# A change to a kernel

A Trainium2 kernel in raw Bass. Each change is traced through the code before it is run; then its result is given, and at the end why.

## The inputs

From the reference program:

~~~python
D_MODEL = 2048
BATCH = 1
SEQ = 256
DEPTH = 2
N_DIFF_HEADS = 4
DIFF_HEAD_DIM = 128
DIFF_V_DIM = 2 * DIFF_HEAD_DIM
N_DIFF_MAPS = 2 * N_DIFF_HEADS
Q_BLOCK = 128
N_RET_HEADS = 4
RET_KEY_DIM = 256
RET_V_DIM = 256
RET_CHUNK = 128
ROPE_BASE = 10000.0
NUM_BUCKETS = 32
MAX_DISTANCE = 128
POOL_WINDOWS = (2, 4, 8, 16)
N_POOL_GROUPS = 4
POOL_GROUP_DIM = D_MODEL // N_POOL_GROUPS
D_FF = 5632
CONV_WIDTH = 3
EPS = 1e-6
NEG_INF = -1e30
DIFF_QK_WIDTH = N_DIFF_HEADS * 2 * DIFF_HEAD_DIM
DIFF_V_WIDTH = N_DIFF_HEADS * DIFF_V_DIM
RET_QK_WIDTH = N_RET_HEADS * RET_KEY_DIM
RET_V_WIDTH = N_RET_HEADS * RET_V_DIM
IN_SPLITS = (DIFF_QK_WIDTH, DIFF_QK_WIDTH, DIFF_V_WIDTH,
             RET_QK_WIDTH, RET_QK_WIDTH, RET_V_WIDTH, RET_V_WIDTH)
IN_WIDTH = sum(IN_SPLITS)
MIX_WIDTH = DIFF_V_WIDTH + RET_V_WIDTH
N_PAR_LAYERS = (DEPTH + 1) // 2
N_POOL_LAYERS = DEPTH // 2
kernel_name = "hybrid_diffattn_retention_pool_convffn"
_drawn_inputs = setup_inputs
def setup_inputs(seed: int = 0) -> dict:
    key = jax.random.key(seed)
    ks = jax.random.split(key, 20)
    f32 = jnp.float32
    nrm = lambda k, shape, s: jax.random.normal(k, shape, f32) * s
    return {
        "x": nrm(ks[0], (BATCH, SEQ, D_MODEL), 1.0),
        "rel_bias": nrm(ks[1], (NUM_BUCKETS, N_DIFF_MAPS), 0.5),
        "mix_norm": 1.0 + nrm(ks[2], (DEPTH, D_MODEL), 0.02),
        "ffn_norm": 1.0 + nrm(ks[3], (DEPTH, D_MODEL), 0.02),
        "final_norm": 1.0 + nrm(ks[4], (D_MODEL,), 0.02),
        "w_in": nrm(ks[5], (N_PAR_LAYERS, D_MODEL, IN_WIDTH), D_MODEL ** -0.5),
        "w_out": nrm(ks[6], (N_PAR_LAYERS, MIX_WIDTH, D_MODEL), MIX_WIDTH ** -0.5),
        "lam_q1": nrm(ks[7], (N_PAR_LAYERS, DIFF_HEAD_DIM), 0.1),
        "lam_k1": nrm(ks[8], (N_PAR_LAYERS, DIFF_HEAD_DIM), 0.1),
        "lam_q2": nrm(ks[9], (N_PAR_LAYERS, DIFF_HEAD_DIM), 0.1),
        "lam_k2": nrm(ks[10], (N_PAR_LAYERS, DIFF_HEAD_DIM), 0.1),
        "diff_subln": 1.0 + nrm(ks[11], (N_PAR_LAYERS, DIFF_V_DIM), 0.02),
        "pool_w": nrm(ks[12], (N_POOL_LAYERS, N_POOL_GROUPS, POOL_GROUP_DIM, POOL_GROUP_DIM), POOL_GROUP_DIM ** -0.5),
        "pool_scale": 1.0 + nrm(ks[13], (N_POOL_LAYERS, D_MODEL), 0.02),
        "w_up": nrm(ks[14], (DEPTH, D_MODEL, 2 * D_FF), D_MODEL ** -0.5),
        "conv_w": nrm(ks[15], (DEPTH, CONV_WIDTH, 2 * D_FF), CONV_WIDTH ** -0.5),
        "conv_b": nrm(ks[16], (DEPTH, 2 * D_FF), 0.01),
        "w_down": nrm(ks[17], (DEPTH, D_FF, D_MODEL), D_FF ** -0.5),
    }
def setup_inputs(seed=0):
    import zlib
    import numpy as np
    out = dict(_drawn_inputs(seed))
    spreads = {}
    factors = {'ffn_norm': 3.319,
     'final_norm': 2.865,
     'lam_k1': 3.146,
     'lam_q2': 3.07,
     'diff_subln': 5.341,
     'pool_scale': 4.934,
     'conv_b': 6.905}
    for name, (base, spread) in spreads.items():
        noise = np.random.default_rng([zlib.crc32(name.encode()), seed]).standard_normal(out[name].shape)
        drawn = base * np.exp(spread * noise) if base else spread * noise
        out[name] = __import__('jax').numpy.asarray(drawn.astype(out[name].dtype))
    for name, factor in factors.items():
        out[name] = (out[name] * factor).astype(out[name].dtype)
    return out
~~~

## The kernel

This version passes the check below. Parts that the changes do not touch are left out, as marked.

~~~python
import math
from contextlib import ExitStack
import concourse.bass as bass
from concourse import mybir
ALU = mybir.AluOpType
ACT = mybir.ActivationFunctionType
AX = mybir.AxisListType
F32 = mybir.dt.float32
F32R = mybir.dt.float32r
P = 128
EPS = 1e-6
LAM_INIT = 0.8 - 0.6 * math.exp(-0.3 * 0)
# ... lines 13 to 15 left out
KT = 4
def trunk_kernel(nc, xT, rel_bias, norm_g, w_in, w_out, lam, subln, pool_w, pool_scale,
                 w_up, conv, w_down, bucket_onehot, rot_cos, rot_sin, decay, pool_matrix, ident_in, flip_in, outT):
    D, S = xT.shape
    DT = D // P
    DEPTH = w_up.shape[0]
    FF = w_down.shape[1]
    FT = FF // P
    COLS = KT * P
    PAIRS = FF // COLS
    DN_UNITS = FF // COLS
    DN_GROUPS = D // COLS
# ... lines 28 to 41 left out
    ACC_AT = {a[2]: i for i, a in enumerate(ACCS)}
# ... lines 43 to 47 left out
    U_UP = [U_OUT + 16, 0]
    U_DN = [U_UP[0] + 8 * PAIRS, 0]
    U_POOL = U_DN[0] + DN_UNITS * DN_GROUPS
    U_UP[1] = U_POOL + 4
    U_DN[1] = U_UP[1] + 8 * PAIRS
    G_OUT = ACC_OUT[-1]
    G_UP = [G_OUT + 4, 0]
    G_DN = [G_UP[0] + 2 * PAIRS, 0]
    G_POOL = G_DN[0] + DN_GROUPS
    G_UP[1] = G_POOL + 4
    G_DN[1] = G_UP[1] + 2 * PAIRS
    DN_USES = [(DN_UNITS - s + RAW_SLOTS - 1) // RAW_SLOTS for s in range(RAW_SLOTS)]
# ... lines 60 to 63 left out
    R_POOL = [n + DN_GROUPS * m for n, m in zip(R_DN[0], DN_USES)]
# ... lines 65 to 84 left out
    TURN = 32
    TAIL = 3
# ... lines 87 to 89 left out
    with ctx:
# ... lines 91 to 99 left out
        sqt = sb("sqt", [P, 4, S])
# ... lines 101 to 153 left out
        ps = ctx.enter_context(nc.psum_tensor("ps", [P, 8, 512], F32))
        def sem(name):
            return ctx.enter_context(nc.semaphore(name))
# ... lines 157 to 165 left out
        w_used = sem("w_used")
# ... lines 167 to 200 left out
        head_kept = sem("head_kept")
        squares_hi = sem("squares_hi")
        squares_lo = sem("squares_lo")
        ones_rounded = sem("ones_rounded")
        ssq_mm = sem("ssq_mm")
        ssq_kept = sem("ssq_kept")
        head_rms = sem("head_rms")
        head_rstd = sem("head_rstd")
        gated_r = sem("gated_r")
        ret_normed = sem("ret_normed")
        mix_f32 = sem("mix_f32")
        mix_hi = sem("mix_hi")
        mix_lo = sem("mix_lo")
        x_half = sem("x_half")
        m_turned = sem("m_turned")
        m_first = sem("m_first")
        m_in = [sem(f"m_in{i}") for i in range(4)]
        x_turned = sem("x_turned")
        half_in = sem("half_in")
        rows_turned = sem("rows_turned")
        quad_there = [sem(f"quad_there{i}") for i in range(4)]
        half_sum = sem("half_sum")
        u_ready = sem("u_ready")
        rows_sent = sem("rows_sent")
        first_turned = sem("first_turned")
        first_there = [sem(f"first_there{i}") for i in range(4)]
        v_there = [sem(f"v_there{i}") for i in range(4)]
        rows_out = sem("rows_out")
        quad_in = [sem(f"quad_in{i}") for i in range(4)]
        y0 = sem("y0")
        y1 = sem("y1")
        y2 = sem("y2")
        silu_done = sem("silu_done")
        gated = sem("gated")
        act_hi = sem("act_hi")
        act_lo = sem("act_lo")
        z_ready = sem("z_ready")
        pooled_mm = sem("pooled_mm")
        weighted = sem("weighted")
        x_rows = sem("x_rows")
        x_there = [sem(f"x_there{i}") for i in range(4)]
# ... lines 242 to 247 stand in the diff
        token_rstd = sem("token_rstd")
        rstd_mm = sem("rstd_mm")
        rstd_copied = sem("rstd_copied")
        scaler = sem("scaler")
        columns_mm = sem("columns_mm")
        columns_out = sem("columns_out")
        out_ready = sem("out_ready")
        out_pool = sem("out_pool")
        out_done = sem("out_done")
        turned_u = sqt[:, :, :].rearrange("p q e -> p (q e)")
        quads_u = sqacc[:, :, :].rearrange("p q e -> p (q e)")
        turned_f = heads[:, 0:4, :].rearrange("p q e -> p (q e)")
        quads_f = heads[:, 4:8, :].rearrange("p q e -> p (q e)")
        turned_v = yv[:, :, :].rearrange("p q e -> p (q e)")
        quads_v = yg[:, :, :].rearrange("p q e -> p (q e)")
        turned_m = qb[0][:, :, :].rearrange("p q e -> p (q e)")
        quads_m = qb[1][:, :, :].rearrange("p q e -> p (q e)")
        x_turned_rows = yv[:, :, :].rearrange("p q e -> p (q e)")
        x_tok = x[:, 12:16, :].rearrange("p q e -> p (q e)")
        y_tok = u[:, :, :].rearrange("p (t k) s -> p t (k s)", t=2)
        LAST_BANK = 4 - 4 * ((G_DN[1] + 3) % 2)
        token = [slice(t * P, (t + 1) * P) for t in range(2)]
        RSTD_BANKS = ((5 - LAST_BANK, 3 + LAST_BANK),
                      (2 + LAST_BANK, 4 - LAST_BANK))
        def tail_weights(i):
            if i == TAIL - 1:
                return hi, lo
            return h[:, 8 * i:8 * i + KT, :], h[:, 8 * i + KT:8 * i + 2 * KT, :]
        rstd_b = rstd[:, 0:S]
        rstd_2 = rstd_b.unsqueeze(1).to_broadcast([P, 2, S])
        rstd_4 = rstd_b.unsqueeze(1).to_broadcast([P, 4, S])
        def acc_banks(i):
            return ps[:, 2 * (i % 2):2 * (i % 2) + 2, :]
        def by_block(view):
            return view.rearrange("p t (b s) -> p t b s", b=2)
        def mirrored(view):
            return by_block(view)[:, :, :, ::-1]
        def acc_out(i):
            G, t, _, _ = ACCS[i]
            return gate[:, 4 * (G - 12) + t:4 * (G - 12) + t + 2, :]
        def wide_bank(G):
            return 4 - 4 * (G % 2)
# ... lines 290 to 295 left out
        def _(sp):
# ... lines 297 to 304 left out
            def send_rows(rows, there=None, fetched=0):
# ... lines 306 to 308 left out
                sp.dma_start(row_store, rows).then_inc(rows_sent, 16)
# ... lines 310 to 384 left out
            for l in range(DEPTH):
# ... lines 386 to 402 left out
                def down_unit(g, j):
                    unit(wdn, KT * j, bass.ds(g * COLS, COLS), U_DN[l], j % 4,
                         g * (DN_UNITS * KT) + free_at(U_DN[l], j))
                if l == 1:
                    for g in range(2):
                        for j in range(DN_UNITS):
                            down_unit(g, j)
                            if g == 1 and j == 4:
                                sp.wait_ge(x_rows, 1)
                                for b in range(4):
                                    for q in range(4):
                                        sp.dma_start(x_tok[b * TURN:(b + 1) * TURN, q * S:(q + 1) * S],
                                                     x_turned_rows[q * TURN:(q + 1) * TURN, b * S:(b + 1) * S]
                                                     ).then_inc(x_there[b], 16)
                with sp.Fori(2 * l, DN_GROUPS) as g:
                    for j in range(DN_UNITS):
# ... lines 419 to 422 left out
                sp.dma_start(out_k[:, 4 * g:4 * g + 4, token[t]], src).then_inc(out_done, 16)
            for t in range(2):
                sp.wait_ge(out_ready, 2 * t + 1)
                rows_out_of(t, 0)
                sp.wait_ge(out_ready, 2 * t + 2)
                rows_out_of(t, 1)
                sp.wait_ge(out_pool, t + 1)
                rows_out_of(t, 2)
            sp.wait_ge(out_done, 16 * 7)
        @block.tensor
        def _(pe):
            def wide_unit(n, base, bank, first, last, moving, ready=None, in_rows=None):
                for kt in range(KT):
                    pe.wait_ge(lo_done, base + KT * n + kt + 1)
                    if ready is not None:
                        ready(kt)
                    mv = moving(kt)
                    def wide(m):
                        pe.matmul(ps[:, bank + m, :], hi[:, kt, m * P:(m + 1) * P], mv, start=first and kt == 0,
                                  stop=False, skip_group_check=True)
                    def narrow(m):
                        return pe.matmul(ps[:, bank + m, S:2 * S], lo[:, kt, m * P:(m + 1) * P], mv[:, 0:S],
                                         start=False, stop=last and kt == KT - 1, skip_group_check=True)
                    if in_rows is None or kt in in_rows:
                        for row in (0, 2):
                            wide(row)
                            wide(row + 1)
                            narrow(row)
                            mm = narrow(row + 1)
                    else:
                        for m in range(4):
                            wide(m)
                            mm = narrow(m)
                    mm.then_inc(w_used, 1)
            def opening(j):
                return (0, 3) if j == 0 else ()
            def base_sums(bank):
                pe.wait_ge(sq_added, SQ_BASE[5])
                pe.wait_ge(evacuated, G_DN[1] + 3)
                for t in range(2):
                    mm = pe.matmul(ps[:, bank, t:t + 1], sqacc[:, 0, token[t]], ones[:, 0:1], start=t == 0, stop=True,
                                   skip_group_check=True)
# ... lines 465 to 470 stand in the diff
                            base_sums(bank)
                        for kt in range(KT):
                            if not t:
                                pe.wait_ge(lo_done, KT * (n + i) + kt + 1)
                            k = KT * (DN_UNITS - TAIL + i) + kt
                            xh, xl = act[:, k, t * P:(t + 1) * P], act[:, k, S + t * P:S + (t + 1) * P]
                            pe.matmul(acc[:, t, :], xh, w_high[:, kt, :], start=False, stop=False, skip_group_check=True)
                            pe.matmul(acc[:, t, :], xh, w_low[:, kt, :], start=False, stop=False, skip_group_check=True)
                            mm = pe.matmul(acc[:, t, :], xl, w_high[:, kt, :], start=False,
                                           stop=i == TAIL - 1 and kt == KT - 1, skip_group_check=True)
                            if t and (i, kt) == NORM_AT:
                                spread_rstd(0)
                    mm.then_inc(tail_mm, 1)
                turn_columns(0, bank + 2)
                spread_rstd(1)
                turn_columns(1, bank + 2)
            def spread_rstd(t):
                pe.wait_ge(token_rstd, t + 1)
                for b in RSTD_BANKS[t]:
# ... lines 490 to 495 stand in the diff
                                   start=m == 0, stop=True, skip_group_check=True)
                mm.then_inc(columns_mm, 1)
            def half_unit(n, acc, first, last, j, ready):
                for kt in range(KT):
                    pe.wait_ge(lo_done, KT * n + kt + 1)
                    ready(kt)
                    for a in range(2):
                        mv = h[:, 8 * j + 2 * kt + a, :]
                        for m in range(2):
                            c = slice(a * HALF + m * P, a * HALF + (m + 1) * P)
                            pe.matmul(acc[:, m, :], hi[:, kt, c], mv, start=first and kt == 0 and a == 0, stop=False,
                                      skip_group_check=True)
                        for m in range(2):
                            c = slice(a * HALF + m * P, a * HALF + (m + 1) * P)
                            mm = pe.matmul(acc[:, m, S:2 * S], lo[:, kt, c], mv[:, 0:S], start=False,
                                           stop=last and kt == KT - 1 and a == 1, skip_group_check=True)
                    mm.then_inc(w_used, 1)
            def first_unit(n, acc):
                for kt in range(KT):
                    t = KT * n + kt
                    pe.wait_ge(hi_done, t + 1)
                    pe.wait_ge(h_hi, t + 1)
                    for b in range(2):
                        pe.matmul(acc[:, b, :], h[:, t, b * P:(b + 1) * P], hi[:, kt, :], start=t == 0, stop=False,
                                  skip_group_check=True)
                    pe.wait_ge(lo_done, t + 1)
                    for b in range(2):
                        pe.matmul(acc[:, b, :], h[:, t, b * P:(b + 1) * P], lo[:, kt, :], start=False, stop=False,
                                  skip_group_check=True)
                    pe.wait_ge(h_lo, t + 1)
                    for b in range(2):
                        mm = pe.matmul(acc[:, b, :], h[:, t, S + b * P:S + (b + 1) * P], hi[:, kt, :], start=False,
                                       stop=n == 3 and kt == KT - 1, skip_group_check=True)
                    mm.then_inc(w_used, 1)
            def token_unit(n, acc, first, last, j, ready=None, src=h, base=0):
                for kt in range(KT):
                    pe.wait_ge(lo_done, base + KT * n + kt + 1)
                    if ready is not None:
                        ready(kt)
                    for t in range(2):
                        xh = src[:, KT * j + kt, t * P:(t + 1) * P]
                        xl = src[:, KT * j + kt, S + t * P:S + (t + 1) * P]
# ... lines 538 to 542 left out
                    mm.then_inc(w_used, 1)
# ... lines 544 to 569 left out
            def attend(a):
# ... lines 571 to 576 left out
                rows = amT[:, :].rearrange("p (b c s) -> p c b s", b=4, c=3)[:, :, ::-1, ::-1]
                for t in range(2):
                    c = slice((a % 2) * HEAD_V + t * P, (a % 2) * HEAD_V + (t + 1) * P)
                    o = ps[:, 7, t * S:(t + 1) * S]
                    pe.matmul(o[:, 0:P], v[:, 0, c], rows[:, 2], start=t == 0, stop=True,
                              skip_group_check=True)
                    pe.matmul(o[:, P:2 * P], v[:, 0, c], rows[:, 0], start=False, stop=False, skip_group_check=True)
                    mm = pe.matmul(o[:, P:2 * P], v[:, 1, c], rows[:, 1], start=False, stop=True,
# ... lines 585 to 663 left out
            for g in range(4):
                G = G_OUT + g
# ... lines 666 to 669 left out
                for j in range(4):
                    def mixed_tile(kt, j=j):
                        pe.wait_ge(mix_lo, (KT * j + kt) // 2 + 1)
                    if g < 2:
                        token_unit(U_OUT + 4 * g + j, ps[:, wide_bank(G):wide_bank(G) + 2, :], j == 0, j == 3, j,
                                   mixed_tile if g == 0 else None, mixed)
                    else:
                        wide_unit(U_OUT + 4 * g + j, 0, wide_bank(G), j == 0, j == 3, lambda kt: mixed[:, KT * j + kt, :],
                                  None, opening(j))
            for l in range(DEPTH):
# ... lines 680 to 708 left out
                def up(i, first):
                    for gt in range(2):
                        G = G_UP[l] + gt
                        pe.wait_ge(evacuated, i * 2 + G - (2 if first and gt == 0 and l == 1 else 1))
                        for j in range(UP_UNITS):
                            def split(kt):
                                pe.wait_ge(h_lo, H_BASE[2 * l + 1] + KT * j + kt + 1)
                            token_unit(U_UP[l] + 4 * gt + j, ps[:, wide_bank(G):wide_bank(G) + 2, :], j == 0,
# ... lines 717 to 719 left out
                            if first and gt == 1 and j == 0:
                                sum_squares(2 * l + 1, wide_bank(G_UP[l]) + 3)
# ... lines 722 to 725 left out
                for g in range(DN_GROUPS):
                    G = G_DN[l] + g
                    pe.wait_ge(evacuated, G - 1)
                    for j in range(DN_UNITS):
                        n, whole = U_DN[l] + DN_UNITS * g + j, j == DN_UNITS - 1
                        pe.wait_ge(act_lo, l * PAIRS + j + 1)
                        if l == 1 and g == DN_GROUPS - 1 and j == DN_UNITS - TAIL:
                            pe.wait_ge(act_lo, (l + 1) * PAIRS)
                            tail_units(n, ps[:, wide_bank(G):wide_bank(G) + 2, :], wide_bank(G + 1))
                            break
                        if l == 1 or g < DN_GROUPS - 1:
                            token_unit(n, ps[:, wide_bank(G):wide_bank(G) + 2, :], j == 0, whole, j, None, act)
                        else:
                            wide_unit(n, 0, wide_bank(G), j == 0, whole, lambda kt: act[:, KT * j + kt, :], None, opening(j))
        @block.scalar
        def _(sc_e):
            a_ = nc.scalar
            def w_hi(n, base, slot, uses, between=None, out=hi, behind=1):
                sc_e.wait_ge(raw_full[slot], uses)
                for kt in range(KT):
                    if n:
                        sc_e.wait_ge(w_used, base + KT * (n - behind) + (kt + 1 if out is hi else 0))
                    a_.activation(out[:, kt, :], raw[:, slot, kt, :], ACT.Copy).then_inc(hi_done, 1)
                    if between is not None:
                        between(kt)
            def h_one(g, m, gain):
                t = g * 4 + m
                a_.activation(h[:, t, 0:S], x[:, t, :], ACT.Copy, scale=gains[:, gain, t:t + 1]).then_inc(h_hi, 1)
# ... lines 754 to 768 left out
            def square(n, g):
# ... lines 770 to 773 left out
                dst = sqt if g else sqacc
                a_.activation(dst[:, :, :], x[:, 4 * g:4 * g + 4, :], ACT.Square).then_inc(sq_ready, 1)
            def root(n, bank):
                sc_e.wait_ge(norm_sum, n + 1)
                w = NORM_COLS[n]
                a_.activation(rms[:, w], ps[:, bank, w], ACT.Sqrt, scale=1.0 / D, bias=eps[:, :]).then_inc(rms_done, 1)
            def exps(a):
                sc_e.wait_ge(negmaxed, a + 1)
                for b, cols in enumerate((slice(0, S), slice(S, S + P))):
                    for m in range(2):
                        i = 2 * b + m
                        a_.activation(sc[:, m, cols], sc[:, m, cols], ACT.Exp, bias=negmx[:, i:i + 1],
                                      accum_out=den[:, i:i + 1]).then_inc(exped, 1)
            def keep_head(n):
# ... lines 788 to 791 left out
                a_.activation(heads[:, 2 * i:2 * i + 2, :], ps[:, 7, :].rearrange("p (t s) -> p t s", t=2),
# ... lines 793 to 795 left out
                a_.activation(sqo[:, :, :], ps[:, 7, :].rearrange("p (t s) -> p t s", t=2),
                              ACT.Square).then_inc(head_kept, 1)
            def round_squares(n):
# ... lines 799 to 801 left out
                a_.activation(sq_hi[:, :], sqo[:, 0, :], ACT.Copy).then_inc(squares_hi, 1)
            def head_root(lo_h, hi_h):
                sc_e.wait_ge(ssq_kept, hi_h)
                c = slice(lo_h % 4, lo_h % 4 + hi_h - lo_h)
                a_.activation(ssq[:, c, :], ssq[:, c, :], ACT.Sqrt, scale=1.0 / HEAD_V, bias=eps[:, :]).then_inc(head_rms, 1)
            def first_half_in(i):
                _, _, n, units = ACCS[i]
                sc_e.wait_ge(w_used, KT * (n + units))
                a_.activation(acc_out(i), acc_banks(i)[:, :, 0:S], ACT.Copy).then_inc(half_in, 1)
            def ret_gate(g):
                sc_e.wait_ge(evacuated, G_OUT - 1 + g)
                a_.activation(gate[:, 4 * g:4 * g + 4, :], gate[:, 4 * g:4 * g + 4, :], ACT.Silu).then_inc(gated_r, 1)
            def mixed_hi(n):
                sc_e.wait_ge(mix_f32, 2 * (n + 1))
                a_.activation(mixed[:, 2 * n:2 * n + 2, 0:S], mt[:, :, :], ACT.Copy).then_inc(mix_hi, 1)
# ... lines 817 to 819 left out
            a_.activation(spare[:, :], eps[:, :], ACT.Copy)
            for n in range(2):
                for kt in range(KT):
# ... lines 823 to 826 left out
                    if n:
                        sc_e.wait_ge(w_used, kt + 1)
                    a_.activation(hi[:, kt, :], raw[:, n, kt, :], ACT.Copy).then_inc(hi_done, 1)
# ... lines 830 to 833 left out
            for n in range(2, 4):
                sc_e.wait_ge(x_in[n], 16)
                for kt in range(KT):
                    h_one(n, kt, 0)
                    sc_e.wait_ge(w_piece(n, kt), 16)
                    sc_e.wait_ge(w_used, KT * (n - 1) + kt + 1)
                    a_.activation(hi[:, kt, :], raw[:, n, kt, :], ACT.Copy).then_inc(hi_done, 1)
            def beside_hi(n):
                def between(kt):
# ... lines 843 to 856 left out
                    if n in (8, 33, 54):
                        a_.activation(spare[:, :], eps[:, :], ACT.Exp if n == 8 else ACT.Sqrt if n == 33 else ACT.Silu)
                    if n == 9:
                        sc_e.wait_ge(lam_sum, 1)
                        a_.activation(lamp[:, 2:4], ps[:, 5, 0:2], ACT.Exp).then_inc(lam_exp, 1)
# ... lines 862 to 865 left out
            for n in range(4, U_OUT):
# ... lines 867 to 873 left out
                if n == 7:
                    root(0, 7)
                    sc_e.wait_ge(strip_mm, 1)
                    a_.activation(strip, ps[0:BD, 4, 0:SPAN], ACT.Copy).then_inc(strip_sb, 1)
# ... lines 878 to 918 left out
            def conv0(q, i, l, gt, ms=range(4)):
                y = yg if gt else yv
                sc_e.wait_ge(u_ready, q + 1)
                for m in ms:
                    t = i * 4 + gt * FT + m
                    a_.activation(y[:, m, :], u[:, m, :], ACT.Identity, scale=cw[:, l, bass.ds(t, 1), 2],
# ... lines 925 to 935 left out
            def silu(q):
                sc_e.wait_ge(y2, q * 4 + 4)
                a_.activation(yg[:, :, :], yg[:, :, :], ACT.Silu).then_inc(silu_done, 1)
            def act_hi_pair(p, i):
                sc_e.wait_ge(gated, p + 1)
                a_.activation(act[:, bass.ds(i * 4, 4), 0:S], yg[:, :, :], ACT.Copy).then_inc(act_hi, 1)
            sc_e.wait_ge(table_in, 16 * N_TABLE)
            for l in range(DEPTH):
                if l == 1:
                    def project_out(g, ts=range(2)):
                        sc_e.wait_ge(w_used, KT * (U_POOL + g + 1))
                        if g == 3:
                            sc_e.wait_ge(pooled_mm, 1)
                        for t in ts:
                            a_.activation(z_of[g][:, t, :], ps[:, POOL_BANKS[g] + t, :], ACT.Copy,
                                          scale=rstd[:, S + t:S + t + 1]).then_inc(z_ready, 1)
                    def last_squares(kt):
                        if kt == 1:
                            sc_e.wait_ge(evacuated, G_DN[0] + 4)
# ... lines 955 to 990 left out
                def v_windows(i, peel):
                    q = i * 2 + (l * 2 * PAIRS - 1)
                    for j in up_windows(i, 0, peel):
                        if peel:
# ... lines 995 to 999 left out
                            if j == 3:
                                if l == 1:
                                    square(3, 2)
                                a_.activation(spare[:, :], eps[:, :], ACT.Sqrt)
# ... lines 1004 to 1008 left out
                def g_windows(i, peel):
                    q = i * 2 + (l * 2 * PAIRS)
                    for j in up_windows(i, 1, peel):
# ... lines 1012 to 1018 left out
                        if j == 1 and peel:
                            root(2 * l + 1, wide_bank(G_UP[l]) + 3)
# ... lines 1021 to 1023 left out
                g_windows(0, True)
                a_.activation(spare[:, :], eps[:, :], ACT.Silu)
                with sc_e.Fori(1, PAIRS) as i:
                    v_windows(i, False)
                    g_windows(i, False)
                q = (l + 1) * 2 * PAIRS - 1
                for j in range(DN_UNITS):
                    spread = None
                    if j in (0, 4):
                        spread = lambda kt: conv0(q - 1 if j == 0 else q, PAIRS - 1, l, j // 4, [kt])
                    if j == 2:
                        spread = lambda kt: quads_back(16 * ((l + 1) * (2 * PAIRS - 1)), kt)
                    w_hi(U_DN[l] + j, 0, j % 4, 16 * (R_DN[l][j % 4] + j // 4 + 1), spread)
                    if j == 0:
                        rows_away(G_DN[l] - 1)
                    if j == 6:
                        silu(q)
                    if j == 7:
                        act_hi_pair((l + 1) * PAIRS - 1, PAIRS - 1)
                def weigh(kt, g):
                    t = 4 * g - 4 + kt
                    sc_e.wait_ge(sq_ready, 4 * 4 + g)
                    a_.activation(x[:, t, :], x[:, t, :], ACT.Copy, scale=gains[:, 4, t:t + 1]).then_inc(weighted, 1)
                for g in range(1, DN_GROUPS):
                    for j in range(DN_UNITS):
                        s = j % 4
                        between = None
                        if j == 6 and l == 0:
                            between = lambda kt: h_one(g - 1, kt, 2)
                        if j == 7 and l == 0 and g == 3:
                            a_.activation(spare[:, :], eps[:, :], ACT.Sqrt)
                        if j == 6 and l == 1:
                            between = lambda kt: weigh(kt, g)
                        i = j - (DN_UNITS - TAIL)
                        if l == 1 and g == DN_GROUPS - 1 and i >= 0:
                            w_hi(U_DN[l] + j, g * (DN_UNITS * KT), s, (g * DN_USES[s] + (R_DN[l][s] + j // 4 + 1)) * 16,
                                 between, tail_weights(i)[0], TAIL)
                            continue
                        w_hi(U_DN[l] + j, g * (DN_UNITS * KT), s, (g * DN_USES[s] + (R_DN[l][s] + j // 4 + 1)) * 16,
                             between)
                        if j == 5:
                            sc_e.wait_ge(evacuated, g + G_DN[l])
# ... lines 1066 to 1073 stand in the diff
                a_.activation(rms[:, t:t + 1], rms[:, 6 + t:7 + t], ACT.Sqrt, scale=1.0 / D,
                              bias=rms[:, 4 + t:5 + t]).then_inc(token_rms, 1)
            def copy_rstd(t):
                sc_e.wait_ge(rstd_mm, 2 * t + 2)
                bank = RSTD_BANKS[t][1]
                a_.activation(rstd[:, token[t]], ps[:, bank, 0:P], ACT.Copy).then_inc(rstd_copied, 1)
            def weigh_columns(t, ms=range(4)):
                sc_e.wait_ge(columns_mm, t + 1)
                for m in ms:
                    a_.activation(yg[:, m, token[t]], ps[:, wide_bank(G_DN[1] + 4) + 2 + t, m * P:(m + 1) * P], ACT.Copy,
                                  scale=gains[:, 4, 12 + m:13 + m]).then_inc(columns_out, 1)
            token_root(0)
            copy_rstd(0)
            token_root(1)
            weigh_columns(0, (0, 1))
            copy_rstd(1)
            weigh_columns(0, (2, 3))
            weigh_columns(1)
            sc_e.wait_ge(columns_out, 8)
            sc_e.dma_start(outT.rearrange("(k p) s -> p k s", p=P)[:, 12:16, :], yg[:, :, :]).then_inc(out_done, 16)
        @block.vector
        def _(ve):
            def w_lo(n, base, slot, kts=range(KT), between=None, halves=(hi, lo)):
                for kt in kts:
                    ve.wait_ge(hi_done, base + KT * n + kt + 1)
                    ve.tensor_tensor(halves[1][:, kt, :], raw[:, slot, kt, :], halves[0][:, kt, :].bitcast(F32),
                                     ALU.subtract).then_inc(lo_done, 1)
                    if between is not None:
                        between(kt)
            def add_squares(n, g):
                ve.wait_ge(sq_ready, 4 * n + g + 1)
                if g > 1:
                    ve.wait_ge(sq_added, SQ_BASE[n] + g - 1)
                ve.tensor_tensor(sqacc[:, :, :], sqacc[:, :, :], sqt[:, :, :], ALU.add).then_inc(sq_added, 1)
            def fold_squares(n):
                ve.wait_ge(sq_added, SQ_BASE[n] + SQ_GROUPS[n] - 1)
                ve.tensor_tensor(sqacc[:, 0:2, :], sqacc[:, 0:2, :], sqacc[:, 2:4, :], ALU.add).then_inc(sq_added, 1)
                ve.wait_ge(sq_added, SQ_BASE[n] + SQ_GROUPS[n])
                ve.tensor_tensor(sqacc[:, 0, :], sqacc[:, 0, :], sqacc[:, 1, :], ALU.add).then_inc(sq_added, 1)
            def fold_last(step):
                if step == 0:
                    ve.wait_ge(sq_ready, 4 * 3)
                    ve.tensor_tensor(sqt[:, 0:2, :], sqt[:, 0:2, :], sqt[:, 2:4, :], ALU.add).then_inc(sq_added, 1)
                if step == 1:
                    ve.wait_ge(sq_added, SQ_BASE[3] - 2)
                    ve.tensor_tensor(sqt[:, 0, :], sqt[:, 0, :], sqt[:, 1, :], ALU.add).then_inc(sq_added, 1)
                if step == 2:
                    ve.wait_ge(sq_added, SQ_BASE[3] - 1)
                    ve.tensor_tensor(sqacc[:, 0, :], sqacc[:, 0, :], sqt[:, 0, :], ALU.add).then_inc(sq_added, 1)
# ... lines 1123 to 1139 left out
            def take_out(i):
# ... lines 1141 to 1143 left out
                if kind == "t":
                    ve.wait_ge(w_used, KT * (n + units))
# ... lines 1146 to 1154 left out
                ve.tensor_tensor(dst, dst, acc[:, :, S:2 * S], ALU.add).then_inc(half_sum, 1)
                ve.wait_ge(half_sum, halves)
                ve.tensor_tensor(dst, dst, rstd_2, ALU.mult).then_inc(evacuated, 1)
            def turn_first_rows():
                ve.wait_ge(w_used, KT * 4)
                rows = acc_banks(0).rearrange("p t (m q f) -> p q (t m) f", m=4, q=4)
                ve.transpose(turned_f.rearrange("p (q k s) -> p q k s", q=4, k=8), rows).then_inc(first_turned, 1)
            def turn_rows(G):
                ve.wait_ge(w_used, KT * (4 * G + 4))
                rows = acc_banks(ACC_AT[4 * G]).rearrange("p t (m q f) -> p q (t m) f", m=4, q=4)
                ve.transpose(turned_u.rearrange("p (q k s) -> p q k s", q=4, k=8), rows).then_inc(rows_turned, 1)
# ... lines 1166 to 1180 left out
            def softmax_front(a):
# ... lines 1182 to 1186 left out
                ve.scalar_tensor_tensor(sc[:, :, 0:S], ps[:, 4:6, 0:S], QK_SCALE, bias[:, 2 * a:2 * a + 2, :],
                                        ALU.mult, ALU.add).then_inc(biased, 1)
                ve.scalar_tensor_tensor(sc[:, :, S:S + P], ps[:, 4:6, S:S + P], QK_SCALE, bias[:, 2 * a:2 * a + 2, P:2 * P],
                                        ALU.mult, ALU.add).then_inc(biased, 1)
# ... lines 1191 to 1195 left out
            def softmax_back(a):
# ... lines 1197 to 1208 left out
                for b, cols in enumerate((slice(0, S), slice(S, S + P))):
                    ve.scalar_tensor_tensor(am[:, cols], sc[:, 1, cols], rden[:, 2 * b + 1:2 * b + 2], am[:, cols],
                                            ALU.mult, ALU.add).then_inc(map2, 1)
# ... lines 1212 to 1217 left out
            def fold_head(n):
                ve.wait_ge(head_kept, 2 * (n + 1))
                ve.tensor_tensor(sqo[:, 0, :], sqo[:, 0, :], sqo[:, 1, :], ALU.add).then_inc(sqo_folded, 1)
# ... lines 1221 to 1268 left out
            def rotate(n, step):
# ... lines 1270 to 1289 left out
                if step == 5:
                    ve.tensor_tensor(second, rot[:, 2], second, ALU.add).then_inc(rotated, 1)
            def turn_mixed(g):
                ve.wait_ge(w_used, KT * (U_OUT + 4 * (g + 1)))
                b = wide_bank(G_OUT + g)
                rows = ps[:, b:b + 2, :].rearrange("p t (m q f) -> p q (t m) f", m=4, q=4)
                ve.transpose(turned_m.rearrange("p (q k s) -> p q k s", q=4, k=8), rows).then_inc(m_turned, 1)
            def add_turned_mixed(g, t):
# ... lines 1298 to 1301 left out
                ve.tensor_tensor(xs, quads, xs, ALU.add).then_inc(evacuated if t else m_first, 1)
            def add_mixed(g):
                ve.wait_ge(w_used, KT * (U_OUT + 4 * (g + 1)))
                b, xs = wide_bank(G_OUT + g), x[:, 4 * g:4 * g + 4, :]
                ve.tensor_tensor(xs, ps[:, b:b + 4, 0:S], xs, ALU.add).then_inc(x_half, 1)
                ve.wait_ge(x_half, g - 1)
                ve.tensor_tensor(xs, ps[:, b:b + 4, S:2 * S], xs, ALU.add).then_inc(evacuated, 1)
# ... lines 1309 to 1352 left out
            for n in range(4, U_OUT):
# ... lines 1354 to 1369 left out
                if n == 9:
# ... lines 1371 to 1373 left out
                    ve.tensor_scalar(lamv[:, 0:1], lamv[:, 1:2], -LAM_INIT, None, ALU.add).then_inc(lam_done, 1)
# ... lines 1375 to 1427 left out
            def turn_first(l):
                ve.wait_ge(w_used, KT * (U_UP[l] + 4))
                if l:
                    ve.wait_ge(act_hi, PAIRS)
                b = wide_bank(G_UP[l])
                rows = ps[:, b:b + 2, :].rearrange("p t (m q f) -> p q (t m) f", m=4, q=4)
                ve.transpose(turned_v.rearrange("p (q k s) -> p q k s", q=4, k=8), rows).then_inc(evacuated, 1)
# ... lines 1435 to 1445 left out
            def turn_up(unit_end, Gp):
                ve.wait_ge(w_used, unit_end)
                b = wide_bank(Gp)
                rows = ps[:, b:b + 2, :].rearrange("p t (m q f) -> p q (t m) f", m=4, q=4)
                ve.transpose(turned_u.rearrange("p (q k s) -> p q k s", q=4, k=8), rows).then_inc(evacuated, 1)
# ... lines 1451 to 1460 left out
            def tap1(q, i, l, gt, ms=range(4)):
                y = yg if gt else yv
                for m in ms:
                    t = i * 4 + gt * FT + m
                    ve.wait_ge(y0, q * 4 + m + 1)
                    ve.scalar_tensor_tensor(y[:, m, 1:S], u[:, m, 0:S - 1], cw[:, l, bass.ds(t, 1), 1], y[:, m, 1:S],
                                            ALU.mult, ALU.add).then_inc(y1, 1)
            def tap0(q, i, l, gt, ms=range(4)):
                y = yg if gt else yv
                for m in ms:
                    t = i * 4 + gt * FT + m
                    ve.wait_ge(y1, q * 4 + m + 1)
                    ve.scalar_tensor_tensor(y[:, m, 2:S], u[:, m, 0:S - 2], cw[:, l, bass.ds(t, 1), 0], y[:, m, 2:S],
                                            ALU.mult, ALU.add).then_inc(y2, 1)
# ... lines 1475 to 1482 left out
            def turn_down(l, g, step):
                ve.wait_ge(w_used, KT * (U_DN[l] + DN_UNITS * (g + 1)))
                b, tok, feat = wide_bank(G_DN[l] + g), step // 4 * TURN, step % 4 * TURN
                rows = ps[tok:tok + TURN, b:b + 2, :].rearrange("p t (m f) -> p t m f", m=4)[:, :, :, feat:feat + TURN]
                cols = u[feat:feat + TURN, :, :].rearrange("p m (t s) -> p t m s", t=2)[:, :, :, tok:tok + TURN]
                ve.transpose(cols, rows).then_inc(x_turned, 1)
            def add_turned(l, g):
                xs = x[:, 4 * g:4 * g + 4, :]
                ve.wait_ge(x_turned, 16 * (3 * l + g + 1))
                ve.tensor_tensor(xs, u[:, :, :], xs, ALU.add).then_inc(evacuated, 1)
            def add_down(l, g):
                ve.wait_ge(w_used, KT * (U_DN[l] + DN_UNITS * (g + 1)))
                b, xs = wide_bank(G_DN[l] + g), x[:, 4 * g:4 * g + 4, :]
                ve.tensor_tensor(xs, ps[:, b:b + 4, 0:S], xs, ALU.add).then_inc(x_half, 1)
                ve.wait_ge(x_half, 2 + l + 1)
                ve.tensor_tensor(xs, ps[:, b:b + 4, S:2 * S], xs, ALU.add).then_inc(evacuated, 1)
            for l in range(DEPTH):
                if l == 1:
                    def pool_out(g):
                        ve.wait_ge(pooled_mm, g + 1)
                        b = POOL_BANKS[g]
                        for m in range(4):
                            t = 4 * g + m
                            last = ve.scalar_tensor_tensor(x[:, t, :], ps[:, b + m // 2, (m % 2) * S:(m % 2 + 1) * S],
                                                         pscale[:, t:t + 1], x[:, t, :], ALU.mult, ALU.add)
# ... lines 1508 to 1570 left out
                        if j == 3:
                            scale_turned(q, i * 32 + 16 * (l * (2 * PAIRS - 1)))
                            act_lo_pair(i + (l * PAIRS - 1), i - 1)
                v_windows(0, True)
                g_first()
                with ve.Fori(1, PAIRS) as i:
                    v_windows(i, False)
                    g_windows(i)
                q = (l + 1) * 2 * PAIRS - 1
                for j in range(DN_UNITS):
                    w_lo(U_DN[l] + j, 0, j % 4)
                    if j == 0:
                        turn_up(KT * U_DN[l], G_DN[l] - 1)
                    if j == 1:
                        tap1(q - 1, PAIRS - 1, l, 0)
                    if j == 2:
                        tap0(q - 1, PAIRS - 1, l, 0)
                    if j == 3:
                        scale_turned(q, 16 * ((l + 1) * (2 * PAIRS - 1)))
                    if j == 5:
                        tap1(q, PAIRS - 1, l, 1)
                        tap0(q, PAIRS - 1, l, 1)
                    if j == 6:
                        gate_values((l + 1) * PAIRS - 1)
                    if j == 7:
                        act_lo_pair((l + 1) * PAIRS - 1, PAIRS - 1)
                for g in range(1, DN_GROUPS):
                    for j in range(DN_UNITS):
                        between = None
                        if 1 <= j <= 4:
                            between = lambda kt: turn_down(l, g - 1, 4 * (j - 1) + kt)
                        if j == 7 and l == 0:
                            between = lambda kt: h_lo_group(2, g - 1, 2, [kt])
                        tail = l == 1 and g == DN_GROUPS - 1 and j >= DN_UNITS - TAIL
                        w_lo(U_DN[l] + DN_UNITS * g + j, 0, j % 4, between=between,
                             halves=tail_weights(j - (DN_UNITS - TAIL)) if tail else (hi, lo))
                        if j == 4:
                            add_turned(l, g - 1)
                        if j == 8 and g > 1:
                            add_squares(2 * l + 2, g - 1)
                        if j == 9 and g == 3:
                            fold_squares(2 * l + 2)
# ... lines 1613 to 1624 stand in the diff
                ve.wait_ge(token_rstd, t + 1)
                ve.tensor_scalar(yv[:, t, 0:P], ident[:, :], rms[:, 2 + t:3 + t], None, ALU.mult).then_inc(scaler, 1)
            def scale_columns(t, g):
                ve.wait_ge(rstd_mm, 2 * t + 1)
                ve.wait_ge(weighted, 12)
# ... lines 1630 to 1645 stand in the diff
        @block.gpsimd
        def _(pool_e):
            g_ = nc.gpsimd
            pool_e.wait_ge(weighted, 12)
            for t in range(2):
                pool_e.wait_ge(rstd_copied, t + 1)
                g_.tensor_tensor(x[:, 8:12, token[t]], x[:, 8:12, token[t]],
                                 rstd[:, token[t]].unsqueeze(1).to_broadcast([P, 4, P]), ALU.mult).then_inc(out_pool, 1)
def _constants(S):
    import numpy as np
    nb, max_dist, span = 32, 128, 384
    dist = 255 - np.arange(span)
    d = np.maximum(dist, 0)
    large = 16 + (np.log(np.maximum(d, 1).astype(np.float32) / np.float32(16)) / np.float32(math.log(max_dist / 16))
                  * np.float32(nb - 16)).astype(np.int32)
    bucket = np.where(d < 16, d, np.minimum(large, nb - 1))
    onehot = np.zeros((nb + 1, span), np.float32)
    onehot[bucket[dist >= 0], np.nonzero(dist >= 0)[0]] = 1.0
    onehot[nb, dist < 0] = -1e30
    inv_freq = (1.0 / (np.float32(10000.0) ** np.linspace(0.0, 1.0, 128, dtype=np.float32))).astype(np.float32)
    ang = inv_freq[:, None] * np.arange(S, dtype=np.float32)[None, :]
    g = 1.0 - 2.0 ** (-5.0 - np.arange(4.0))
    rel = np.arange(S)[None, None, :] - np.arange(128)[:, None, None]
    decay = np.where(rel >= 0, g[None, :, None] ** np.maximum(rel, 0), 0.0) / 16.0
    lag = np.arange(S)[None, :] - np.arange(S)[:, None]
    pool = np.stack([((lag >= 0) & (lag < w)) / np.minimum(np.arange(1, S + 1), w)[None, :] - (lag == 0)
                     for w in POOL_WINDOWS], axis=1).astype(np.float32)
    return {
        "bucket_onehot": onehot,
        "rot_cos": np.cos(ang.astype(np.float64)).astype(np.float32),
        "rot_sin": np.sin(ang.astype(np.float64)).astype(np.float32),
        "decay": decay.astype(np.float32),
        "pool_matrix": np.concatenate([pool[:128], pool[128:, :, 128:]], axis=2),
        "ident": np.eye(128, dtype=np.float32),
    }
def kernel(**inputs):
    import numpy as np
    import concourse.bacc as _bacc
    from concourse.bass_utils import run_bass_kernel_spmd as _run
    a = {k: np.asarray(v) for k, v in inputs.items()}
    depth = a["w_up"].shape[0]
    S = a["x"].shape[1]
# ... lines 1688 to 1723 left out
~~~

## The check

Each version is built for the chip and then run in the instruction-level simulator with its race detector on. The run must end, and the outputs must be finite and agree with the reference within bounds. A version can fail by a data race, a semaphore race, a deadlock, NaN or inf, wrong values, a read of memory that it has not written, or a refusal by the build. The simulator fills memory that was never written with NaN and refuses most reads of bytes that still belong to an earlier tile.

## Change 1, to the kernel above

~~~diff
--- before.py
+++ after.py
@@ -242,6 +242,7 @@
         tail_mm = sem("tail_mm")
         base_mm = sem("base_mm")
         base_ready = sem("base_ready")
+        rows_seeded = sem("rows_seeded")
         rows_added = sem("rows_added")
         rows_squared = sem("rows_squared")
         token_rms = sem("token_rms")
@@ -465,6 +466,8 @@
                 mm.then_inc(base_mm, 1)
             def tail_units(n, acc, bank):
                 for t in range(2):
+                    if t:
+                        pe.wait_ge(rows_seeded, 1)
                     for i in range(TAIL):
                         w_high, w_low = tail_weights(i)
                         if not t and i == TAIL - 1:
@@ -490,6 +493,7 @@
                     pe.matmul(ps[:, b, 0:P], rms[:, 2 + t:3 + t].to_broadcast([P, P]), ident[:, :], start=True,
                               stop=True, skip_group_check=True).then_inc(rstd_mm, 1)
             def turn_columns(t, bank):
+                pe.wait_ge(rows_added, t + 1)
                 pe.wait_ge(scaler, t + 1)
                 for m in range(4):
                     mm = pe.matmul(ps[:, bank + t, m * P:(m + 1) * P], y_tok[:, t, m * P:(m + 1) * P], yv[:, t, 0:P],
@@ -1066,8 +1070,12 @@
                             square(2 * l + 2, g - 1)
             a_.activation(spare[:, :], eps[:, :], ACT.Sqrt)
             def token_root(t):
-                sc_e.wait_ge(rows_added, t + 1)
-                a_.activation(sqt[:, 2 * t:2 * t + 2, :].rearrange("p k s -> p (k s)"), y_tok[:, t, :], ACT.Square,
+                if t:
+                    sc_e.wait_ge(tail_mm, 2)
+                else:
+                    sc_e.wait_ge(rows_added, 1)
+                y = ps[:, wide_bank(G_DN[1] + 3) + 1, :] if t else y_tok[:, 0, :]
+                a_.activation(sqt[:, 2 * t:2 * t + 2, :].rearrange("p k s -> p (k s)"), y, ACT.Square,
                               accum_out=rms[:, 6 + t:7 + t]).then_inc(rows_squared, 1)
                 sc_e.wait_ge(rows_squared, t + 1)
                 sc_e.wait_ge(base_ready, 1)
@@ -1613,12 +1621,21 @@
                         if l == 1 and g == 1 and j == 0:
                             ve.transpose(x_turned_rows.rearrange("p (b k c) -> p b k c", b=4, k=8),
                                          x[:, 12:16, :].rearrange("p m (t b s) -> p b (m t) s", t=2, b=4)).then_inc(x_rows, 1)
-            def add_rows(t):
-                ve.wait_ge(tail_mm, t + 1)
-                rows = ps[:, wide_bank(G_DN[1] + 3) + t, :].rearrange("p (m q c) -> p q m c", m=4, q=4)
-                old = x_tok.rearrange("p (q m t c) -> p t q m c", q=4, m=4, t=2)[:, t]
-                ve.tensor_tensor(y_tok[:, t, :].rearrange("p (m q c) -> p q m c", m=4, q=4), rows, old,
-                                 ALU.add).then_inc(rows_added, 1)
+            def old_rows(t):
+                return x_tok.rearrange("p (q m t c) -> p t q m c", q=4, m=4, t=2)[:, t]
+            def sums(t):
+                return ps[:, wide_bank(G_DN[1] + 3) + t, :]
+            def by_quarter(rows):
+                return rows.rearrange("p (m q c) -> p q m c", m=4, q=4)
+            def seed_rows():
+                ve.wait_ge(w_used, KT * (U_DN[1] + DN_UNITS * DN_GROUPS - TAIL))
+                ve.tensor_tensor(by_quarter(sums(1)), by_quarter(sums(1)), old_rows(1), ALU.add).then_inc(rows_seeded, 1)
+            def add_rows():
+                ve.wait_ge(tail_mm, 1)
+                ve.tensor_tensor(by_quarter(y_tok[:, 0, :]), by_quarter(sums(0)), old_rows(0), ALU.add).then_inc(rows_added, 1)
+            def keep_rows():
+                ve.wait_ge(tail_mm, 2)
+                ve.tensor_copy(y_tok[:, 1, :], sums(1)).then_inc(rows_added, 1)
             def token_inverse(t):
                 ve.wait_ge(token_rms, t + 1)
                 ve.reciprocal(rms[:, 2 + t:3 + t], rms[:, t:t + 1]).then_inc(token_rstd, 1)
@@ -1630,16 +1647,17 @@
                 bank = RSTD_BANKS[t][0]
                 xs = x[:, 4 * g:4 * g + 4, token[t]]
                 ve.tensor_tensor(xs, ps[:, bank, 0:P].unsqueeze(1).to_broadcast([P, 4, P]), xs, ALU.mult).then_inc(out_ready, 1)
+            for b in range(4):
+                ve.wait_ge(x_there[b], 64)
+            seed_rows()
             ve.wait_ge(base_mm, 1)
             ve.tensor_scalar(rms[:, 4:6], ps[:, wide_bank(G_DN[1] + 4), 0:2], 1.0 / D, EPS, ALU.mult, ALU.add
                              ).then_inc(base_ready, 1)
-            for b in range(4):
-                ve.wait_ge(x_there[b], 64)
-            add_rows(0)
+            add_rows()
             token_inverse(0)
             scale_columns(0, 0)
             scale_columns(0, 1)
-            add_rows(1)
+            keep_rows()
             token_inverse(1)
             scale_columns(1, 0)
             scale_columns(1, 1)
~~~

### Trace

1. The diff, hunk by hunk.
- Hunk 1: new semaphore `rows_seeded`.
- Hunk 2: PE waits `rows_seeded >= 1` before the t=1 half of `tail_units`.
- Hunk 3: `turn_columns(t)` gains `pe.wait_ge(rows_added, t + 1)`.
- Hunk 4: `token_root(1)` waits `tail_mm >= 2` instead of `rows_added >= 2` and squares PSUM bank `wide_bank(G_DN[1] + 3) + 1` instead of `y_tok[:, 1, :]`.
- Hunk 5: `add_rows(t)` splits in three. `seed_rows` adds `old_rows(1)` into `sums(1)` in PSUM, `add_rows` does t=0 as before, and `keep_rows` copies `sums(1)` to `y_tok[:, 1, :]`.
- Hunk 6: the `x_there` waits move ahead of the `base_mm` wait, `seed_rows()` follows them, and `keep_rows()` replaces `add_rows(1)`.

2. Numbers. COLS = 512, PAIRS = DN_UNITS = 11, DN_GROUPS = 4, TAIL = 3. `G_OUT` comes from lines left out, so write B = `wide_bank(G_DN[1] + 3)`, which is 0 or 4. `LAST_BANK` has the same formula, so it equals B. The accumulator `acc` is banks B and B+1, `sums(0)` is bank B and `sums(1)` is bank B+1. The other wide bank is B' = 4 − B. `RSTD_BANKS` is ((5,3),(2,4)) for B=0 and ((1,7),(6,0)) for B=4, that is ((B'+1, B+3), (B+2, B')). None of these is B+1. `turn_columns` writes B'+2+t.

3. Is `seed_rows` ordered after PE's earlier writes to bank B+1? It waits for `w_used >= KT * (U_DN[1] + 44 - 3)` = 4·(U_DN[1] + 41). The tail starts at g=3, j=8, so n = U_DN[1] + 33 + 8 = U_DN[1] + 41. Each `token_unit` ends every kt with `mm.then_inc(w_used, 1)`, so the count is reached when unit U_DN[1]+40 finishes kt=3. The tail matmuls increment `tail_mm`, not `w_used`. The Trainium skill, "TensorE: Matmul & The Clock Gate", states that matmuls complete in program order, so every earlier write to B+1 is done at that count.

4. Does PE touch B+1 while the seed runs? In that window PE runs the t=0 half into `acc[:, 0, :]`, which is bank B, and `base_sums` into B'. The t=1 half waits `rows_seeded >= 1`, which is attached to the seeding instruction. PE and VectorE are on different banks throughout.

5. Do the t=1 matmuls add onto the seeded data? They all carry `start=False`. The Trainium skill, "PSUM — Partial Sum Buffer", states that VectorE writes leave the written-bits alone and that such a matmul adds where the bit is set; it warns that a nonzero seed is overwritten where the bit is clear. Units j=0..7 of group 3 wrote `acc[:, 1, :]`; the matmul lines of `token_unit` are left out. After those units the only start-flagged matmul before the t=1 half ends is `start=t == 0` in `base_sums` on B', and `spread_rstd(0)` on B'+1 and B+3. Neither clears B+1, so the seed is kept and the bank ends as partial sum plus residual plus tail, the value the old `add_rows(1)` formed.

6. Legality of new operands. `seed_rows` has one PSUM input, one SBUF input and an fp32 PSUM output with the same pattern as its PSUM input, shape [128, 4, 4, 32]. `keep_rows` copies [128, 512] fp32 from PSUM to SBUF. ScalarE reads one bank of 512 fp32 into a [128, 512] view of `sqt`. All are allowed operands. `old_rows(1)` is `x_tok`, filled by four DMAs per b, 4·16 = 64 on `x_there[b]`, and the waits for 64 stand before `seed_rows()`.

7. Can the new waits form a cycle? VectorE reaches `seed_rows` after its last `w_lo`, which needs `hi_done` from ScalarE's tail `w_hi`. For i=2 (unit U_DN[1]+43, `behind` = 3, `out is hi`) that waits `w_used >= 4·(U_DN[1]+40) + kt + 1`, at most 4·(U_DN[1]+41), which PE supplies before the tail. PE then needs `lo_done`, `sq_added` and `evacuated` for t=0, all produced earlier in VectorE's stream. `seed_rows` needs nothing from the tail. PE's t=1 half reaches `spread_rstd(0)`, waiting `token_rstd >= 1`: VectorE gives it after `base_mm`, `tail_mm` = 1 and `token_rms` = 1, none of which depends on t=1. `turn_columns(1)` needs `rows_added` = 2, from `keep_rows` after `tail_mm` = 2. No cycle appears in the printed lines.

8. The wait that went away. Before the change `scaler` implied `rows_added` through `token_rstd` and `token_rms`. For t=1 that chain now bypasses `keep_rows`, and the new `pe.wait_ge(rows_added, t + 1)` orders PE's read of `y_tok[:, 1, :]` after it directly; `scaler` also covers it, since its increment is on a VectorE instruction behind `keep_rows`. `rows_added` is incremented only by VectorE, to 1 by `add_rows` and to 2 by `keep_rows`, so each wait is met by one instruction. `rows_seeded` has one increment and one wait.

9. Who reads bank B+1 after `tail_mm` = 2? Two engines do.
- ScalarE, `token_root(1)`: `sc_e.wait_ge(tail_mm, 2)`, then the Square of `ps[:, wide_bank(G_DN[1] + 3) + 1, :]`.
- VectorE, `keep_rows`: `ve.wait_ge(tail_mm, 2)`, then `ve.tensor_copy(y_tok[:, 1, :], sums(1))`.
Both cover all 128 partitions and all 512 columns.

10. Does anything order these two reads? ScalarE before the Square has waited on `rows_added >= 1`, `rows_squared >= 1`, `base_ready >= 1` and `rstd_mm >= 2` in `copy_rstd(0)`. The only VectorE work this implies ends at `token_inverse(0)`, ahead of `keep_rows`. VectorE before `keep_rows` has waited on `token_rms >= 1`, `token_rstd >= 1`, `rstd_mm >= 1`, `weighted >= 12`. The latest ScalarE work this implies is `token_root(0)`. The wait `token_rms >= 2`, which would follow the Square, sits in `token_inverse(1)`, after `keep_rows`. The wait `rows_added >= 2` on ScalarE was removed by hunk 4. So neither read precedes the other, and one increment releases both.

11. Is a read beside a read a fault? The PSUM page cited in step 5 counts two engines on one bank and quadrant at once as a collision, ScalarE read with VectorE read included, with wrong data for the readers. The surrounding code separates such readers: `RSTD_BANKS[t]` holds the same values in two banks, index 0 for VectorE's `scale_columns` and index 1 for ScalarE's `copy_rstd`. Bank B+1 has no second copy. This is an unordered pair of accesses to one PSUM bank.

12. Remaining places. `keep_rows` writes the upper half of `u`, last read by `add_turned(1, 2)`, whose `evacuated` increment (`G_DN[1] + 3`) PE awaits in `base_sums` ahead of `tail_mm`, so the write is ordered. ScalarE's write to `sqt[:, 2:4, :]` lost the `rows_added >= 2` wait but still follows `base_ready`, which follows `base_mm` and `sq_added >= SQ_BASE[5]`. `seed_rows` and the next VectorE instruction share no bytes: bank B+1 against B' and `rms[:, 4:6]`.

13. Weighing. The seed is ordered on both sides, keeps its written-bits and causes no cycle. The one fault found is the pair of reads of bank B+1 by ScalarE and VectorE, unordered on every schedule and released by the same `tail_mm` value. It is met before any output comparison. The residual doubt is whether the detector counts a read beside a read on one bank; if not, the values would agree. The forecast is a PSUM bank conflict reported as a data race.

Verdict before the run: it fails with a data race (chance of passing: 22 in 100).

### Result

The version failed with a data race.

~~~text
PsumBankConflict: PSUM bank conflict (core 0): Activation READ(ps) and the earlier DVE READ(ps) both use PSUM bank 1, partitions 0-31, and nothing orders them: the earlier instruction is DVE instruction #2321 and engine Activation is only synchronized with DVE instructions through #2317.
Prior Instruction I-13085 : DVE TensorCopy wait:S[tail_mm]>=2 out=[dt.float32@u_set+512:[[1024, 128], [1, 512]]] in=[dt.float32@ps_set+512:[[4096, 128], [1, 512]]]  update:S[rows_added]++1
Current Instruction I-9861 : ACT Activation wait:S[tail_mm]>=2 out=[dt.float32@sqt_set+512:[[1024, 128], [1, 512]], dt.float32@rms_set+7:[[258, 128], [1, 1]]] in=[dt.float32@ps_set+512:[[4096, 128], [1, 512]], 0, 1, 0] func=ActivationFunctionType.Square  update:S[rows_squared]++1
~~~

## Trying a fix

Steps 9 to 11 found this. Bank 1 is `sums(1)`; DVE #2321 is the TensorCopy of `keep_rows`, and the Activation is the Square of `token_root(1)`, ordered only through #2317. Both wait `tail_mm` 2. The copy must follow the Square, which keeps the Square's direct PSUM read.

~~~diff
--- before.py
+++ after.py
@@ -1636,4 +1636,5 @@
             def keep_rows():
                 ve.wait_ge(tail_mm, 2)
+                ve.wait_ge(rows_squared, 2)
                 ve.tensor_copy(y_tok[:, 1, :], sums(1)).then_inc(rows_added, 1)
             def token_inverse(t):
~~~

`rows_squared` reaches 2 only when the second Square completes, so VectorE's copy follows ScalarE's read. The Square needs `tail_mm` 2 and, through `copy_rstd(0)`, `rstd_mm` 2; neither needs `keep_rows`, so no cycle forms. `turn_columns(1)` still waits for `rows_added` 2. The remaining risks are a later fault hidden by this one, or wrong values from the seeded bank, whose result has not yet been compared. Both look small. Chance of passing: 89 in 100.

The patched version passed the check.

The run confirms that the added wait removes the conflict and brings no deadlock, and that the seeded bank gives values within bounds; the patched version was not run on a chip. The patch cures the fault: `keep_rows` now follows the second Square. The copy did not have to be the later read: a wait on the Square for `rows_added >= 2` would have ordered the pair as well. The `tail_mm` wait beside it is now implied.

## Why change 1 failed

The deciding rule comes from the Trainium skill, "PSUM — Partial Sum Buffer": two engines on one bank and quadrant at once collide, read against read included. Before the change only `add_rows(1)` read the tail's sums from this bank, and ScalarE squared `y_tok` in SBUF after its wait for `rows_added >= 2`.

On a chip the harm comes whenever the reads overlap: that page reports status 1004 and wrong data for colliding readers (not run here).

The trace in hindsight. Steps 9 to 11 decided it, and they hold. The message settles the doubt of step 13: the detector counts a read beside a read on one bank. It also fixes B of step 2 at 0, since the shared bank is 1. Step 5 rested on left-out lines, the matmuls of `token_unit`; step 2 left B open because `ACC_OUT`, from which `G_OUT` comes, is set in left-out lines, and steps 3 and 7 leaned on left-out lines for counts of `w_used`. The patched version keeps `seed_rows` and the new PE waits unchanged, so in the simulator the seed survives and no deadlock arises. The trace named no second fault, and the run showed none.

To carry over. When a change moves an engine's read from an SBUF copy to the PSUM bank itself, list every engine that reads or writes that bank in the same quadrants and check that waits order each pair of accesses on two engines. Two readers released by the same producer count are not ordered by that count, and ScalarE and VectorE reads of one bank and quadrant collide when they overlap.
